# A change to a kernel

A Trainium2 kernel in Tile. Each change is traced through the code before it is run; then its result is given, and at the end why.

## The inputs

From the reference program:

~~~python
D_MODEL = 1024
BATCH = 1
SEQ = 1024
DEPTH = 1
HEAD_DIM = 64
N_ATTN_HEADS = 16
D_ATTN = N_ATTN_HEADS * HEAD_DIM
N_RWKV_HEADS = D_MODEL // HEAD_DIM
D_RWKV = N_RWKV_HEADS * HEAD_DIM
ROPE_DIM = HEAD_DIM // 4
ROPE_THETA = 500000.0
DILATED_GROUPS = ((128, 1), (512, 4), (2048, 16))
BLOCK = 128
DECAY_LORA = 64
ICLR_LORA = 64
GATE_LORA = 128
D_FF = -(-8 * D_MODEL // (3 * 256)) * 256
RMS_EPS = 1e-6
GN_EPS = 64e-5
N_BRANCHES = 2
D_SHIFTED = 3 * D_RWKV + DECAY_LORA + ICLR_LORA + GATE_LORA
D_IN_PROJ = 3 * D_ATTN + D_SHIFTED + N_BRANCHES * D_MODEL
kernel_name = "hybrid_dilated_attn_rwkv7_block"
_drawn_inputs = setup_inputs
def setup_inputs(seed: int = 0) -> dict:
    key = jax.random.key(seed)
    ks = jax.random.split(key, 22)
    f32 = jnp.float32
    L = DEPTH
    def nrm(k, shape, scale):
        return jax.random.normal(k, shape, f32) * scale
    return {
        "x": nrm(ks[0], (BATCH, SEQ, D_MODEL), 1.0),
        "norm_mix_g": 1.0 + nrm(ks[1], (L, D_MODEL), 0.02),
        "w_in": nrm(ks[2], (L, D_MODEL, D_IN_PROJ), D_MODEL ** -0.5),
        "shift_mu": jax.random.uniform(ks[3], (L, D_SHIFTED), f32),
        "decay_w0": jax.random.uniform(ks[4], (L, D_RWKV), f32, -6.0, 1.0),
        "decay_w2": nrm(ks[5], (L, DECAY_LORA, D_RWKV), 0.1 * DECAY_LORA ** -0.5),
        "iclr_a0": nrm(ks[6], (L, D_RWKV), 0.1),
        "iclr_a2": nrm(ks[7], (L, ICLR_LORA, D_RWKV), 0.1 * ICLR_LORA ** -0.5),
        "gate_g2": nrm(ks[8], (L, GATE_LORA, D_RWKV), GATE_LORA ** -0.5),
        "k_k": 0.85 + nrm(ks[9], (L, D_RWKV), 0.02),
        "k_a": 1.0 + nrm(ks[10], (L, D_RWKV), 0.02),
        "r_k": nrm(ks[11], (L, N_RWKV_HEADS, HEAD_DIM), 0.1),
        "ln_x_w": 1.0 + nrm(ks[12], (L, D_RWKV), 0.02),
        "ln_x_b": nrm(ks[13], (L, D_RWKV), 0.02),
        "proj_attn": nrm(ks[14], (L, D_ATTN, D_MODEL), D_ATTN ** -0.5),
        "proj_rwkv": nrm(ks[15], (L, D_RWKV, D_MODEL), D_RWKV ** -0.5),
        "w_out": nrm(ks[16], (L, D_MODEL, D_MODEL), D_MODEL ** -0.5),
        "norm_ffn_g": 1.0 + nrm(ks[17], (L, D_MODEL), 0.02),
        "ffn_w_gate": nrm(ks[18], (L, D_MODEL, D_FF), D_MODEL ** -0.5),
        "ffn_w_up": nrm(ks[19], (L, D_MODEL, D_FF), D_MODEL ** -0.5),
        "ffn_w_down": nrm(ks[20], (L, D_FF, D_MODEL), D_FF ** -0.5),
        "norm_final_g": 1.0 + nrm(ks[21], (D_MODEL,), 0.02),
    }
def setup_inputs(seed=0):
    import zlib
    import numpy as np
    out = dict(_drawn_inputs(seed))
    spreads = {}
    factors = {'norm_mix_g': 4.18,
     'decay_w2': 64.0,
     'iclr_a0': 4.132,
     'iclr_a2': 4.331,
     'k_k': 200.0,
     'k_a': 8.0,
     'ln_x_w': 200.0,
     'ln_x_b': 200.0,
     'norm_ffn_g': 31.512,
     'norm_final_g': 20.729}
    for name, (base, spread) in spreads.items():
        noise = np.random.default_rng([zlib.crc32(name.encode()), seed]).standard_normal(out[name].shape)
        drawn = base * np.exp(spread * noise) if base else spread * noise
        out[name] = __import__('jax').numpy.asarray(drawn.astype(out[name].dtype))
    for name, factor in factors.items():
        out[name] = (out[name] * factor).astype(out[name].dtype)
    return out
~~~

## The kernel

This version passes the check below. Parts that the changes do not touch are left out, as marked.

~~~python
from contextlib import ExitStack
import numpy as np
import concourse.bass as bass
import concourse.tile as tile
from concourse import mybir
from concourse.masks import make_identity
F32 = mybir.dt.float32
F32R = mybir.dt.float32r
BF16 = mybir.dt.bfloat16
AF = mybir.ActivationFunctionType
ALU = mybir.AluOpType
PSUM = bass.MemoryType.PSUM
P = 128
S = 1024
DM = 1024
KT = DM // P
NH = 16
HD = 64
NPAIR = NH // 2
HALF = 512
# ... lines 21 to 26 stand in the diff
SOFT = 24 + 4 * LAG + 16
EG = 1.0
S0 = 0.3
S1 = 0.7
SE = 0.6
PB = (4, 4)
GATES = ((), {2: (0,), 4: (1,), 6: (2,), 8: (3,), 10: (4, 5), 11: (6, 7), 12: (8, 9), 13: (10, 11), 14: (12, 13), 15: (14,)}, {7: (15,)})
DECAY = float(np.exp(np.float64(-0.5)))
C_K, C_V, C_SH, C_LORA, C_GLO, C_GA, C_GB = 1024, 2048, 3072, 6144, 6272, 6400, 7424
def host_constants():
    half = 8
    inv = np.float32(500000.0) ** (-np.arange(half, dtype=np.float32) * np.float32(2.0 / 16))
    ang = np.arange(S, dtype=np.float32)[:, None] * inv.astype(np.float32)[None, :]
    cos, sin = np.cos(ang).astype(np.float32).T, np.sin(ang).astype(np.float32).T
    rc = np.ones((P, S), np.float32)
    rs = np.zeros((P, S), np.float32)
# ... lines 43 to 48 left out
    d = 7 * P + np.arange(P)[:, None] - np.arange(S)[None, :]
# ... lines 50 to 67 left out
        "c_blk16": np.kron(np.ones((2, 1)), np.kron(np.eye(4), np.ones((16, 1)))).astype(np.float32),
        "c_reset": np.ascontiguousarray(reset),
    }
VECS = [
    ("norm_mix_g", 0, 8), ("shift_mu", 8, 26), ("decay_w0", 34, 8), ("iclr_a0", 42, 8),
    ("k_k", 50, 8), ("k_a", 58, 8), ("r_k", 66, 8), ("ln_x_w", 74, 8), ("ln_x_b", 82, 8),
    ("norm_ffn_g", 90, 8),
# ... lines 75 to 80 stand in the diff
def mixed(*jobs):
    live = [[g, (e - s) / n, s + 0.5 * (e - s) / n] for g, n, s, e in jobs]
    while live:
        j = min(live, key=lambda j: j[2])
        j[2] += j[1]
        try:
# ... lines 87 to 91 left out
def run(*jobs, first_only=False):
    n = jobs[0][1]
    for g in mixed(*jobs):
        if g is jobs[0][0]:
# ... lines 96 to 98 left out
class K:
# ... lines 100 to 108 left out
    def setup(self, n0):
        nc, a = self.nc, self.a
        self.xt = [n0.tile([P, DM], F32, tag="xt", name=f"xt{i}", bufs=8) for i in range(8)]
        for i in range(4):
            nc.sync.dma_start(self.xt[i], a["x"][0, i * P : (i + 1) * P, :])
        self.ident = self.const.tile([P, P], F32, name="ident")
        make_identity(nc, self.ident)
# ... lines 116 to 120 left out
        self.oka = self.const.tile([P, 8], F32, name="oka")
        nc.scalar.preload_act_table_set("sqrt_and_others")
        for names, eng in ((VECS[:1], nc.sync), (VECS[1:], nc.gpsimd)):
            rows = self.wp.tile([P, P], F32, tag="wraw", name=f"rows{len(names)}", bufs=3)
            nc.vector.memset(rows, 0.0)
            for n, o, c in names:
                src = a[n].rearrange("l (c p) -> (l c) p", p=P) if n != "r_k" else a[n].rearrange(
# ... lines 128 to 140 left out
    def v(self, name, i):
        o = V0[name] + i
        return self.vec[:, o : o + 1]
    def rstd(self, pool, src, name):
        nc = self.nc
        junk = pool.tile([P, DM], F32, tag="nj", name=f"nj_{name}", bufs=1)
        st = pool.tile([P, 2], F32, tag="nst", name=f"nst_{name}", bufs=4)
        nc.scalar.activation(junk, src, AF.Square, accum_out=st[:, 0:1])
# ... lines 149 to 164 left out
    def weights(self, src, name, lo_eng=None, pools=None):
        nc = self.nc
        src = src.rearrange("(k p) m -> p k m", p=P)
        out = []
        n = KT // 2
        for i in range(2):
            raw = self.wp.tile([P, n, P], F32, tag="wraw", name=f"wr_{name}_{i}", bufs=3)
            nc.sync.dma_start(raw, src[:, i * n : (i + 1) * n, :])
            whi, wlo = (pl.tile([P, n, P], F32R, tag=tag, name=f"w{x}_{name}_{i}", bufs=b)
                        for x, (pl, tag, b) in zip("hl", (pools,) * 2 if pools else ((self.wp, "whi", 3), (self.wp, "wlo", 3))))
            nc.scalar.copy(whi, raw)
# ... lines 176 to 198 left out
    def gemm_both(self, w, act, name, psum):
        nc = self.nc
        pgs = [psum.tile([P, HALF], F32, tag="g", name=f"pg_{name}_{u}") for u in range(2)]
        n = 3 * KT
        i = 0
        for k, (whi, wlo) in enumerate(w):
            for lw, x in ((whi, 0), (whi, 1), (wlo, 0)):
                for u in range(2):
                    nc.tensor.matmul(pgs[u], lw, act[u][x][:, k, :], start=(i == 0), stop=(i == n - 1),
# ... lines 208 to 224 stand in the diff
        with tc.tile_pool(name="n0", bufs=1) as pool, tc.tile_pool(name="n0p", bufs=3, space=PSUM) as ps:
            self.setup(pool)
            for half in range(2):
                xs = []
                for j in range(4):
                    i = half * 4 + j
                    xt = self.xt[i]
                    r = self.rstd(pool, xt, f"x{i}")
                    nc.vector.tensor_scalar(out=xt, in0=xt, scalar1=r, scalar2=None, op0=ALU.mult)
                    xs.append(xt)
                self.h.append(self.act("h", half))
                self.to_features(xs, self.h[half], half, "norm_mix_g", ps)
    def attention(self, oa, fill, ob, pb):
        nc, tc, a = self.nc, self.tc, self.a
        with ExitStack() as ctx:
            pool = lambda n, b, **k: ctx.enter_context(tc.tile_pool(name=n, bufs=b, reuse_waits="tile", **k))
            cp, self.sb = pool("ac", 1), pool("asb", 2)
            self.ps = pool("aps", 2, space=PSUM)
            self.rope = cp.tile([P, 2, S], F32, name="rope")
            nc.sync.dma_start(self.rope, a["c_rope"].rearrange("p (i s) -> p i s", i=2))
            self.nbias = cp.tile([P, S], F32, name="nbias")
            nc.sync.dma_start(self.nbias, a["c_bias"])
            self.qsw = [cp.tile([P, HALF], F32, name=f"qsw{i}") for i in range(2)]
            for q in self.qsw:
                nc.gpsimd.memset(q, 0.0)
            self.nsw, self.stk, self.vt, self.probs, self.ob = 0, {}, {}, {}, {}
# ... lines 251 to 262 left out
    def attn_gemm(self, pr):
        nc, sb, ps, h = self.nc, self.sb, self.ps, self.h
# ... lines 265 to 267 left out
        def put():
            if late:
                u, t = late.pop()
                pt = ps.tile([P, HALF], F32, tag="pt", name=f"ptv{pr}_{u}", bufs=2)
                for j in range(4):
                    nc.tensor.transpose(pt[:, j * P : (j + 1) * P], t[:, j * P : (j + 1) * P], self.ident)
                pv = pt.rearrange("p (j x d) -> p j x d", j=4, x=2)
                dst = vt[:, 4 * u : 4 * u + 4]
# ... lines 276 to 295 left out
    def attn_qk(self, pr, kind, off):
        nc, sb, h, stk = self.nc, self.sb, self.h, self.stk
        w_in = self.a["w_in"][0]
        w = self.weights(w_in[:, off + pr * P : off + (pr + 1) * P], f"{kind}{pr}", nc.gpsimd)
        for u in range(2):
# ... lines 301 to 315 left out
            for hh in range(2):
                A, B = hh * HD, (1 - hh) * HD
                st = sb.tile([P, HALF], F32R, tag=f"st{kind}{hh}", name=f"st_{nm}_{hh}",
# ... lines 319 to 330 left out
    def attn_scores(self, pr, g, hh):
        nc, sb, ps, nbias, stk = self.nc, self.sb, self.ps, self.nbias, self.stk
        nm = f"{pr}_{g}_{hh}"
        probs = self.probs[pr, g, hh] = []
        for j in range(4):
# ... lines 336 to 341 left out
            last = None
            for b in range(g + 1):
                n = min(HALF, nk - b * HALF)
                sc = ps.tile([P, HALF], F32, tag="sc", name=f"sc{nm}_{j}_{b}", bufs=3)
                kk = stk[pr, "k", hh, b][:, :n]
# ... lines 347 to 349 left out
                nc.vector.tensor_tensor_reduce(
                    out=pb[:, b * HALF : b * HALF + n], in0=sc[:, :n], in1=nbias[:, bo : bo + n],
                    scale=1.0, scalar=(3.0e38 if last is None else last), op0=ALU.add, op1=ALU.min,
                    accum_out=mn[:, b : b + 1])
                last = mn[:, b : b + 1]
# ... lines 355 to 362 left out
    def attn_values(self, pr, g, hh, oa):
        nc, sb, ps = self.nc, self.sb, self.ps
        nm = f"{pr}_{g}_{hh}"
        probs, vt = self.probs[pr, g, hh], self.vt[pr]
        if hh == 0:
            self.ob[g] = sb.tile([P, HALF], F32, tag="ob", name=f"ob{pr}_{g}", bufs=2)
        ob = self.ob[g]
# ... lines 370 to 376 left out
                pt = ps.tile([P, HALF], F32, tag="pt", name=f"pt{nm}_{kb}", bufs=2)
# ... lines 378 to 390 left out
        A = hh * HD
        nc.scalar.copy(ob[A : A + HD], po[HD:P])
        nc.vector.tensor_tensor(out=ob[A : A + HD], in0=po[0:HD], in1=ob[A : A + HD], op=ALU.add)
        if hh == 1:
            nc.sync.dma_start(oa[pr * P : (pr + 1) * P, g * HALF : (g + 1) * HALF], ob)
    def attn_soft(self, pr, oa):
        for i, (g, hh) in enumerate(UNITS):
# ... lines 398 to 408 left out
    def shifted(self, sb, pg, i, u, prev, tag, nm, bufs):
# ... lines 410 to 415 left out
        nc.scalar.activation(tmp[:, 1:], pg, AF.Copy, scale=self.v("shift_mu", i))
        xm = sb.tile([P, HALF], F32, tag=tag, name=f"xm_{nm}", bufs=bufs)
        nc.vector.scalar_tensor_tensor(out=xm, in0=pg, scalar=self.omu[:, i : i + 1], in1=tmp[:, 0:HALF],
                                       op0=ALU.mult, op1=ALU.add)
        return xm, tmp
    def lora(self, sd, ad, gd):
        nc, a, h, sb = self.nc, self.a, self.h, self.rb
        w_in = a["w_in"][0]
        R = (slice(0, HD), slice(HD, P))
        w2, g2 = (sb.tile([P, DM], F32, tag="uv", name=n, bufs=2) for n in ("w2", "g2"))
# ... lines 426 to 432 stand in the diff
            for B in R:
                nc.scalar.copy(whh[B, i, :], w2[A])
            nc.vector.tensor_tensor(out=wll[A], in0=w2[A], in1=whh[A, i, :], op=ALU.subtract)
        nc.scalar.copy(ghi, g2)
        nc.vector.tensor_tensor(out=glo, in0=g2, in1=ghi, op=ALU.subtract)
        la, gl = [], []
        for dst, nm, c0, i, tag in ((la, "lora", C_LORA, 24, "rk"), (gl, "glo", C_GLO, 25, "tt")):
            w = self.w_lora if dst is la else self.weights(w_in[:, c0 : c0 + P], nm)
            prev = None
# ... lines 442 to 448 stand in the diff
                        nc.scalar.copy(x2[A, j, :], xm[A])
                        nc.vector.tensor_tensor(out=x2[B, j, :], in0=xm[A], in1=x2[A, j, :], op=ALU.subtract)
                else:
                    nc.scalar.activation(xm, xm, AF.Sigmoid)
                    nc.scalar.copy(x2[:, 0, :], xm)
                    nc.vector.tensor_tensor(out=x2[:, 1, :], in0=xm, in1=x2[:, 0, :], op=ALU.subtract)
                dst.append(x2)
                yield
        n = 0
        for pr in range(NPAIR):
            ms = slice(pr * P, (pr + 1) * P)
            for u in range(2):
                cs = slice(u * HALF, (u + 1) * HALF)
                x, y = la[u], gl[u]
                for kind, dst, bias, parts in (
                    ("w", sd, "decay_w0", ((whh[:, 0, ms], x[:, 0, :]), (wll[R[0], ms], x[R[0], 0, :]))),
                    ("a", ad, "iclr_a0", ((whh[:, 1, ms], x[:, 1, :]), (wll[R[1], ms], x[R[1], 1, :]))),
                    ("g", gd, None, ((ghi[:, ms], y[:, 0, :]), (ghi[:, ms], y[:, 1, :]), (glo[:, ms], y[:, 0, :]))),
                ):
                    pg = self.rp.tile([P, HALF], F32, tag=("pm", "lv", "pm", "st")[n % 4], name=f"pl{kind}{pr}_{u}",
# ... lines 469 to 471 left out
                    t = sb.tile([P, HALF], F32, tag=("am", "gg", "sy", "sg")[n % 4], name=f"lt{kind}{pr}_{u}", bufs=1)
                    if bias:
                        self.last_sigmoid = nc.scalar.activation(t, pg, AF.Sigmoid, bias=self.v(bias, pr))
                    else:
                        nc.vector.tensor_copy(t, pg)
                    nc.sync.dma_start(dst[ms, cs], t)
                    n += 1
                yield
    def rwkv(self, sd, ad, gd, ob, first, fill):
        nc, tc, a = self.nc, self.tc, self.a
        with ExitStack() as ctx:
            pool = lambda n, b, **k: ctx.enter_context(tc.tile_pool(name=n, bufs=b, reuse_waits="tile", **k))
            self.rc, self.rb = pool("rc", 1), pool("rb", 1)
            self.rp = pool("rp", 1, space=PSUM)
# ... lines 486 to 489 left out
            self.off16 = self.rc.tile([P, L], F32, name="off16")
# ... lines 491 to 493 left out
            nc.sync.dma_start(self.off16, a["c_off16"])
            nc.vector.tensor_copy(self.bones, self.cent)
            nc.vector.scalar_tensor_tensor(out=self.cent, in0=self.cent, scalar=-1.0 / HD, in1=self.ident,
                                           op0=ALU.mult, op1=ALU.add)
            self.blk16 = self.rc.tile([P, 4], F32, name="blk16")
            nc.sync.dma_start(self.blk16, a["c_blk16"])
            self.td, self.tdt = (self.rc.tile([P, NCH, L], F32, name=n) for n in ("td", "tdt"))
            self.d2 = [self.dram.tile([2, 2 * NCH * 65 * L], F32, name=f"d2_{i}") for i in range(2)]
            nc.gpsimd.memset(self.td, 0.0)
            zero = self.td.rearrange("p c s -> p (c s)")
            for d in self.d2:
                for i in range(2):
                    flat = d[i].rearrange("(p f) -> p f", p=P)
                    nc.sync.dma_start(flat[:, :HALF], zero)
                    nc.sync.dma_start(flat[:, HALF:], zero[:, : flat.shape[1] - HALF])
            self.xm, self.svs, self.unit, self.feat, self.py, self.rk = {}, {}, {}, {}, {}, {}
            self.xd = {x: self.dram.tile([DM, S], F32, name=f"xd{x}") for x in "rkv"}
            dd = (sd, ad)
            N = 2 * NPAIR
            gates = lambda ms: [self.gate_gemm(m) for m in ms]
            pres, bons, outs, feats = {}, {}, {}, {}
            run((chain_of([self.lora(sd, ad, gd), self.rwkv_gemm([(0, "k"), (1, "k")])]), 1, 0.0, 1.0))
            with tc.issue_after(self.last_sigmoid.ins):
                pre = nc.scalar.preload_act_table_set("natural_log_exp_and_others")
            with tc.issue_after(pre.ins):
                run((self.rwkv_feat(0, dd, "k"), 4, 0.1, 0.5), (self.rwkv_pre(0), 12, 0.6, 1.0),
# ... lines 520 to 526 stand in the diff
                f = [self.rwkv_gemm(later[:k])] if later else []
                nf = 9 * min(k, len(later))
                later = later[k:]
                ms = fill.get(n, ())
                f += gates(ms)
                nf += 9 * len(ms)
                pres[n + 1], bons[n + 1] = self.rwkv_pre(n + 1), self.rwkv_bonus(n + 1)
                feats[n + 2], outs[n] = self.rwkv_feat(n + 2, dd), self.rwkv_out(n, gd, ob)
                own = {"last": pres.get(n), "pre": pres[n + 1] if n + 1 < N else None, "bonus": bons[n + 1] if n + 1 < N else None,
# ... lines 536 to 539 left out
    ALONG = (("last", "pre"), ("pre",), ("pre",), ("pre", "out"), ("out", "pre"), ("pre",), ("pre", "feat"),
             ("pre", "feat"), ("feat",), ("pre", "feat"), ("pre", "bonus"), ("pre", "bonus"))
    def unit_steps(self, n, own):
        chain = self.rwkv_chain(n)
        for along in self.ALONG:
            next(chain, None)
            for x in along:
                if own[x] is not None:
                    next(own[x], None)
            yield
    def rwkv_gemm(self, tiles):
        nc, a, sb = self.nc, self.a, self.rb
        h = self.h
        for pr, kind in tiles:
# ... lines 554 to 557 left out
            for u in range(2):
                pg = yield from self.gemm_steps(w, h, u, f"s{kind}{pr}")
                xm, prev = self.shifted(sb, pg, i0 + pr, u, prev, "xs", f"{kind}{pr}_{u}", 1)
                nc.sync.dma_start(self.xd[kind][pr * P : (pr + 1) * P, u * HALF : (u + 1) * HALF], xm)
                yield
    def gate_gemm(self, m):
        nc = self.nc
        c0 = C_GA + m * P
        w = self.weights(self.a["w_in"][0][:, c0 : c0 + P], f"sg{m}", nc.gpsimd)
        for u in range(2):
            pg = yield from self.gemm_steps(w, self.h, u, f"sg{m}")
            t = self.wp.tile([P, HALF], F32, tag="sh", name=f"gt{m}_{u}", bufs=2)
            nc.scalar.copy(t, pg)
            nc.sync.dma_start(self.gates[m * P : (m + 1) * P, u * HALF : (u + 1) * HALF], t)
            yield
    def head_parts(self, src, nm):
        nc, sb = self.nc, self.rb
        hi = sb.tile([P, HALF], F32R, tag="hsh", name=f"hsh_{nm}", bufs=1)
        lo = sb.tile([P, HALF], F32R, tag="hsl", name=f"hsl_{nm}", bufs=1)
        nc.scalar.copy(hi, src)
        nc.vector.tensor_tensor(out=lo, in0=src, in1=hi, op=ALU.subtract)
        return hi, lo
    def head_sums(self, parts, nm):
        nc = self.nc
        hi, lo = parts
        pss = self.rp.tile([P, HALF], F32, tag="st", name=f"pm{nm}", bufs=1)
# ... lines 584 to 586 left out
    def rsqrt(self, x, nm):
        nc, sb = self.nc, self.rb
        y = sb.tile([P, HALF], F32, tag="hsh", name=f"rq_{nm}", bufs=1)
        t = sb.tile([P, HALF], F32, tag="hsl", name=f"rt_{nm}", bufs=1)
        nc.scalar.activation(y, x, AF.Ln)
        nc.scalar.activation(y, y, AF.Exp, scale=-0.5)
        nc.scalar.activation(t, y, AF.Square)
# ... lines 594 to 625 stand in the diff
        pt = f("pt", 3, [P, NCH, L + 1])
        V.memset(pt[:, :, 0:1], 1.0)
        A_.activation(pt[:, :, 1:], ch(sg), AF.Exp, scale=-DECAY)
        pi = f("pi", 2)
        A_.activation(pi, sg, AF.Exp, scale=DECAY)
        yield
        sq = f("sq")
        for x, c in enumerate(xs):
            A_.activation(sq[:, c], k[:, c], AF.Square, scale=col("k_k", x))
        parts = self.head_parts(sq, f"ss_{nm}")
        yield
        pss = self.head_sums(parts, f"ss_{nm}")
        TS(out=sq, in0=pss, scalar1=1e-24, scalar2=None, op0=ALU.max)
        yield
        self.rsqrt(sq, f"ss_{nm}")
        kk = f("kk", 2)
        for x, c in enumerate(xs):
            STT(out=kk[:, c], in0=k[:, c], scalar=col("k_k", x), in1=sq[:, c], op0=ALU.mult, op1=ALU.mult)
# ... lines 644 to 650 stand in the diff
        yield
# ... lines 652 to 728 stand in the diff
               in1=t16[:, j : j + 1, :m_].broadcast_to([L, n_, m_]), op=ALU.mult)
            TT(out=t16[:, j + 1 :, :m_], in0=t16[:, j + 1 :, :m_], in1=tm[:, :n_, :m_], op=ALU.add)
            if j in (4, 9):
                yield
        V.tensor_copy(tp[:, 1], t16.rearrange("p i j -> p j i"))
# ... lines 734 to 749 stand in the diff
        ta = f("a16", 1, [P, NCH, 32])
        Q = [slice(32 * i, 32 * i + 32) for i in range(4)]
        pw = lv("ta", [P, NCH, 32])
        for c in range(NCH):
            for hh in range(2):
                R = Q[2 * hh]
                T_.matmul(pw[R, c, :], tdt[R, c, 0:32], wt[R, c, 0:32], start=True, stop=True)
        for hh in range(2):
            R = Q[2 * hh]
# ... lines 759 to 765 stand in the diff
        w2 = f("w2", 1, [P, NCH, 32])
        pw = lv("w2", [P, NCH, 32])
# ... lines 768 to 774 stand in the diff
        pw = lv("t2", [P, NCH, 32])
        for c in range(NCH):
            for hh in range(2):
                R, R1 = Q[2 * hh], Q[2 * hh + 1]
                T_.matmul(pw[R, c, :], w2[R1, c, :], tt[R1, c, 32:64], start=True, stop=True)
        for hh in range(2):
# ... lines 781 to 792 stand in the diff
        pb = self.head_sums(parts, f"bonus_{nm}")
        V.tensor_tensor(out=rk, in0=pb, in1=v, op=ALU.mult)
# ... lines 795 to 857 stand in the diff
        yield
        pvr = self.head_sums(parts, f"var_{nm}")
# ... lines 860 to 871 stand in the diff
        for u, (hi, lo) in enumerate(halves):
            for k in range(KT):
                pool, tag, b = bufs[n % len(bufs)]
                n += 1
                raw = pool.tile([P, HALF], F32, tag=tag, name=f"or{src.tensor.name}{u}_{k}", bufs=b)
                nc.sync.dma_start(raw, src[k * P : (k + 1) * P, u * HALF : (u + 1) * HALF])
                nc.scalar.copy(hi[:, k, :], raw)
# ... lines 879 to 881 left out
    def proj_rwkv(self, ob, pb):
        nc = self.nc
        act = [self.act("ob", u) for u in range(2)]
        yield from self.load_act(ob, act, ((self.wp, "wraw", 3), (self.sb, "rt", 2)))
        for m in range(KT):
            ms = slice(m * P, (m + 1) * P)
# ... lines 888 to 894 left out
    def merge(self, x1, oa, pb, rest):
        nc, tc, a = self.nc, self.tc, self.a
        NQ = 4
        W = DM // NQ
        wq = []
        def w_quarter(pool, q):
            hi, lo = (pool.tile([P, KT, W], F32R, tag=x, name=f"wo{x}{q}") for x in ("woh", "wol"))
            for k in range(0, KT, 2):
                raw = self.wp.tile([P, 2, W], F32, tag="wraw", name=f"wor{q}_{k}", bufs=3)
                src = a["w_out"][0][k * P : (k + 2) * P, q * W : (q + 1) * W]
                nc.sync.dma_start(raw, src.rearrange("(k p) m -> p k m", p=P))
                nc.scalar.copy(hi[:, k : k + 2, :], raw)
# ... lines 907 to 911 left out
        with pool("woa", 1) as wa, pool("mgq", 2, space=PSUM) as ps:
            with pool("mg", 2) as sb, pool("oa", 1) as op, ExitStack() as pctx:
# ... lines 914 to 921 left out
                for m in range(KT):
# ... lines 923 to 929 left out
                    for u in range(2):
                        cs = slice(u * HALF, (u + 1) * HALF)
                        sa, sg = (sb.tile([P, HALF], F32, tag=x, name=f"{x}{m}_{u}") for x in ("sga", "sgb"))
# ... lines 933 to 947 left out
            with pool("wob", NQ - 1) as wb:
                for q in range(1, NQ):
                    w_quarter(wb, q)
                for q, (whi, wlo) in enumerate(wq):
                    for i in range(8):
# ... lines 953 to 960 left out
                        dst = x1[:, i, q * W : (q + 1) * W]
                        nc.vector.tensor_tensor(out=dst, in0=pt, in1=dst, op=ALU.add)
    def second_norm(self, rp, x1):
        tc, nc = self.tc, self.nc
        acts, raws = [], {}
        with tc.tile_pool(name="n2", bufs=1, side="right", reuse_waits="tile") as pool, \
                tc.tile_pool(name="n2p", bufs=3, space=PSUM, side="right", reuse_waits="tile") as ps:
            for half in range(2):
                xs = []
                for j in range(4):
                    i = half * 4 + j
                    r = self.rstd(pool, x1[:, i, :], f"y{i}")
                    xt = pool.tile([P, DM], F32, tag="xt", name=f"yt{i}", bufs=5)
# ... lines 974 to 994 left out
    def second_sums(self, xp, sp4, s3, acts, raws, ss):
        nc = self.nc
        H = KT // 2
# ... lines 998 to 1013 left out
    def split(self, src, hi, lo, eng=None):
        nc = self.nc
        nc.scalar.copy(hi, src)
        (eng or nc.vector).tensor_tensor(out=lo, in0=src, in1=hi, op=ALU.subtract)
    def ffn(self, xp, x1, out):
        nc, tc, a = self.nc, self.tc, self.a
        V, T_ = nc.vector, nc.tensor
        TT = V.tensor_tensor
        NP = NF // 2
        H = KT // 2
# ... lines 1024 to 1028 left out
        TI = {"T1": 0, "T3": 1, "T4": 2, "T2": 3}
        wdn = a["ffn_w_down"][0]
        def down_raw(p, j, home):
# ... lines 1032 to 1035 left out
            if wn in TI:
                src = td[j][TI[wn]]
            else:
                r0, c0 = 2 * j + (wn[1] == "2"), int(wn[2] == "2")
                src = wdn[r0 * P : (r0 + 1) * P, c0 * HALF : (c0 + 1) * HALF]
# ... lines 1041 to 1043 left out
        with ExitStack() as ctx:
# ... lines 1045 to 1050 left out
            rp = [rpool.tile([P, n, HALF], F32, name=f"a{n}") for n in (H, KT)][::-1]
            acts, raws = self.second_norm(rp, x1)
            sb = ctx.enter_context(pool("ff", 1, side="right"))
            ps = ctx.enter_context(pool("ffq", 6, space=PSUM))
# ... lines 1055 to 1065 left out
            def down_sums(j):
                w = sw.tile([P, 2, 2, HALF], F32, tag="wr", name=f"wd{j}", bufs=4)
                src = a["ffn_w_down"][0][2 * j * P : (2 * j + 2) * P, :]
# ... lines 1069 to 1076 left out
            def load(j):
                r = {}
                for kind, name in (("g", "ffn_w_gate"), ("u", "ffn_w_up")):
                    t = r[kind] = sw.tile([P, KT, 2, P], F32, tag="wr", name=f"w{kind}{j}", bufs=4)
                    src = a[name][0][:, 2 * j * P : (2 * j + 2) * P]
# ... lines 1082 to 1086 left out
            for x in range(2):
# ... lines 1088 to 1090 left out
                for u in range(2):
# ... lines 1092 to 1094 left out
                    pu = self.gemm(wu, acts, u, f"fu{x}")
# ... lines 1096 to 1109 left out
            A = {"A11": of(acts[0], k0), "A12": of(acts[0], k1), "A22": of(acts[1], k1), "S3": of(acts[1], k0),
                 "S1": two(s12, k0), "S2": two(s12, k1), "S4": two(sp4, k0)}
            finish(0, f)
            ORDER = (("A11", "B11", "a"), ("S2", "T2", "b"), ("A12", "B21", "a"), ("S3", "T3", "c"), ("S1", "T1", "d"),
# ... lines 1114 to 1117 left out
            def prep(j, p, kind):
# ... lines 1119 to 1140 left out
                src = {"B11": b11, "B21": b21, "B22": b22, "T1": t1, "T2": t2, "T3": b12, "T4": t2}[ORDER[p][1]]
# ... lines 1142 to 1325 left out
~~~

## The check

Each version is built for the chip and then run in the instruction-level simulator with its race detector on. The run must end, and the outputs must be finite and agree with the reference within bounds. A version can fail by a data race, a semaphore race, a deadlock, NaN or inf, wrong values, a read of memory that it has not written, or a refusal by the build. The simulator fills memory that was never written with NaN and refuses most reads of bytes that still belong to an earlier tile. Tile gives a tile its slot at its first write; tiles of one tag take their slots in the order in which the code first writes them, while other ready work may be reordered; a deadlock over slots is found when the kernel is built.

## Change 1, to the kernel above

~~~diff
--- before.py
+++ after.py
@@ -21,6 +21,10 @@
 NF = 2816 // P
 L = 64
 NCH = HALF // L
+UP = 2
+UW = HALF // UP
+NC = NCH // UP
+NQ = S // UW
 NEG = -1.0e30
 UNITS = ((0, 0), (1, 0), (0, 1), (1, 1))
 LAG = 2
@@ -75,6 +79,8 @@
 ]
 V0 = {n: o for n, o, _ in VECS}
 NV = 98
+def by_pair(t):
+    return t.rearrange("p (x t) -> p x t", x=UP)
 def chain_of(gens):
     for g in gens:
         yield from g
@@ -208,17 +214,6 @@
                                      skip_group_check=True)
                 i += 1
         return pgs
-    def traced(self):
-        return self.nc.cur_bb.bb.instructions
-    def in_order(self, start, engines):
-        last = {}
-        for i in list(self.traced()[start:]):
-            if i.engine in engines:
-                if i.engine in last:
-                    self.tc.add_manual_dep(
-                        i, last[i.engine].name,
-                        mybir.DependencyInfo(mybir.DependencyClass.NoSync, mybir.DependencyReason.DATA), reason="in order")
-                last[i.engine] = i
     def first_norm(self):
         nc, tc = self.nc, self.tc
         self.h = []
@@ -426,7 +421,7 @@
         nc.sync.dma_start(w2[R[0]], a["decay_w2"][0])
         nc.sync.dma_start(w2[R[1]], a["iclr_a2"][0])
         nc.sync.dma_start(g2, a["gate_g2"][0])
-        whh = sb.tile([P, 2, DM], F32R, tag="ab", name="whh", bufs=2)
+        whh = sb.tile([P, 2, DM], F32R, tag="g", name="whh", bufs=2)
         wll = sb.tile([P, DM], F32R, tag="bk", name="wll", bufs=1)
         ghi, glo = (sb.tile([P, DM], F32R, tag="bkt", name=n, bufs=2) for n in ("ghi", "glo"))
         for i, A in enumerate(R):
@@ -442,7 +437,7 @@
             for u in range(2):
                 pg = yield from self.gemm_steps(w, h, u, nm)
                 xm, prev = self.shifted(sb, pg, i, u, prev, tag, f"{nm}{u}", 2)
-                x2 = sb.tile([P, 2, HALF], F32R, tag=("aab" if dst is la else "sv"), name=f"{nm}x{u}", bufs=2)
+                x2 = sb.tile([P, 2, HALF], F32R, tag=("ar" if dst is la else "sv"), name=f"{nm}x{u}", bufs=2)
                 if dst is la:
                     nc.scalar.activation(xm[R[0]], xm[R[0]], AF.Tanh)
                     for j, (A, B) in enumerate((R, R[::-1])):
@@ -520,7 +515,6 @@
                     (self.rwkv_feat(1, dd), 4, 0.7, 0.85), (self.rwkv_bonus(0), 2, 0.85, 1.0),
                     (self.rwkv_gemm([(0, "r"), (0, "v"), (1, "r"), (1, "v")]), 36, 0.0, 0.6),
                     (chain_of(gates(first)), 9 * len(first) + 1, 0.6, 1.0))
-            start = len(self.traced())
             later = [(q + i, x) for q in range(2, NPAIR, 2) for i, x in ((0, "k"), (1, "k"), (0, "r"), (0, "v"), (1, "r"), (1, "v"))]
             for n in range(N):
                 k = 3 if n < 2 else 1 + n % 2
@@ -594,32 +588,26 @@
         nc.vector.scalar_tensor_tensor(out=t, in0=x, scalar=-0.5, in1=t, op0=ALU.mult, op1=ALU.mult)
         nc.vector.scalar_tensor_tensor(out=x, in0=t, scalar=1.5, in1=y, op0=ALU.add, op1=ALU.mult)
     def block_of(self, d, n):
-        pp, qd = n // 4, n % 4
-        W = HALF // 2
-        return d[2 * pp * P : (2 * pp + 2) * P, qd * W : (qd + 1) * W].rearrange("(x p) t -> p x t", x=2)
+        pp, qd = n // NQ, n % NQ
+        return d[UP * pp * P : UP * (pp + 1) * P, qd * UW : (qd + 1) * UW].rearrange("(x p) t -> p x t", x=UP)
     def loaded(self, n, kinds):
         for x in kinds:
             t = self.xm[x, n] = self.rb.tile([P, HALF], F32, tag=f"xm{x}", name=f"xm{x}_{n}", bufs=2)
-            self.nc.sync.dma_start(t.rearrange("p (x t) -> p x t", x=2), self.block_of(self.xd[x], n))
+            self.nc.sync.dma_start(by_pair(t), self.block_of(self.xd[x], n))
     def rwkv_feat(self, n, dd, kinds="krv"):
-        nc, sb, ps = self.nc, self.rb, self.rp
-        V, A_, T_ = nc.vector, nc.scalar, nc.tensor
-        pp, qd = n // 4, n % 4
-        nm = f"{pp}_{qd}"
-        src = lambda d: self.block_of(d, n)
+        nc, sb = self.nc, self.rb
+        V, A_ = nc.vector, nc.scalar
+        pp = n // NQ
+        nm = f"{pp}_{n % NQ}"
         f = lambda tag, bufs=1, shape=None: sb.tile(shape or [P, HALF], F32, tag=tag, name=f"{tag}_{nm}", bufs=bufs)
-        pm = lambda n, shape=None: ps.tile(shape or [P, HALF], F32, tag="pm", name=f"pm{n}_{nm}", bufs=2)
-        H0, H1 = slice(0, L), slice(L, P)
-        heads = ((0, H0, H1), (1, H1, H0))
-        col = lambda n, x: self.v(n, 2 * pp + x)
+        col = lambda n, x: self.v(n, UP * pp + x)
         ch = lambda t: t.rearrange("p (c t) -> p c t", t=L)
         TT, STT, TS = V.tensor_tensor, V.scalar_tensor_tensor, V.tensor_scalar
         sd, ad = dd
         sg, at = f("sg"), f("at", 2)
-        xs = (slice(0, HALF // 2), slice(HALF // 2, HALF))
-        halves = lambda t: t.rearrange("p (x t) -> p x t", x=2)
-        nc.sync.dma_start(halves(sg), src(sd))
-        nc.sync.dma_start(halves(at), src(ad))
+        xs = [slice(x * UW, (x + 1) * UW) for x in range(UP)]
+        nc.sync.dma_start(by_pair(sg), self.block_of(sd, n))
+        nc.sync.dma_start(by_pair(at), self.block_of(ad, n))
         self.loaded(n, kinds)
         k = self.xm["k", n]
         V.tensor_tensor_scan(sg, self.reset, sg, 0.0, op0=ALU.mult, op1=ALU.add)
@@ -644,7 +632,7 @@
         ka = sq
         for x, c in enumerate(xs):
             A_.activation(ka[:, c], at[:, c], AF.Identity, scale=col("k_a", x),
-                          bias=self.oka[:, 2 * pp + x : 2 * pp + x + 1])
+                          bias=self.oka[:, UP * pp + x : UP * pp + x + 1])
         TT(out=k, in0=k, in1=ka, op=ALU.mult)
         TT(out=at, in0=at, in1=kk, op=ALU.mult)
         self.feat[n] = (pt, pi, kk, at)
@@ -652,77 +640,72 @@
     def rwkv_pre(self, n):
         nc, sb, ps = self.nc, self.rb, self.rp
         V, A_, T_ = nc.vector, nc.scalar, nc.tensor
-        pp, qd = n // 4, n % 4
-        nm = f"{pp}_{qd}"
+        nm = f"{n // NQ}_{n % NQ}"
         f = lambda tag, bufs=1, shape=None: sb.tile(shape or [P, HALF], F32, tag=tag, name=f"{tag}_{nm}", bufs=bufs)
         pm = lambda n, shape=None: ps.tile(shape or [P, HALF], F32, tag="pm", name=f"pm{n}_{nm}", bufs=2)
         H0, H1 = slice(0, L), slice(L, P)
-        heads = ((0, H0, H1), (1, H1, H0))
+        heads = ((0, H0), (1, H1))
         ch = lambda t: t.rearrange("p (c t) -> p c t", t=L)
+        flat = lambda t: t.rearrange("p i t -> p (i t)")
         TT, STT = V.tensor_tensor, V.scalar_tensor_tensor
         lv = lambda n, shape, tag="lv": ps.tile(shape, F32, tag=tag, name=f"lv{n}_{nm}", bufs=1)
         pt, pi, kk, at = self.feat[n]
         self.loaded(n, [x for x in "rv" if (x, n) not in self.xm])
         r, k, v = (self.xm[x, n] for x in "rkv")
-        ab = f("ab", 2, [P, NCH, 2, 2, L])
+        ar = f("ar", 2, [P, NCH, 2, L])
         bk = f("bk", 1, [P, NCH, 2, L])
-        for hh, A, _ in heads:
-            STT(out=ab[A, :, hh, 0, :], in0=ch(kk)[A], scalar=-1.0, in1=pt[A, :, 0:L], op0=ALU.mult, op1=ALU.mult)
-            TT(out=ab[A, :, hh, 1, :], in0=ch(r)[A], in1=pt[A, :, 1:], op=ALU.mult)
-            TT(out=bk[A, :, hh, :], in0=ch(at)[A], in1=ch(pi)[A], op=ALU.mult)
-            TT(out=bk[A, :, 1 - hh, :], in0=ch(k)[A], in1=ch(pi)[A], op=ALU.mult)
-            yield
+        STT(out=ar[:, :, 0, :], in0=ch(kk), scalar=-1.0, in1=pt[:, :, 0:L], op0=ALU.mult, op1=ALU.mult)
+        TT(out=bk[:, :, 0, :], in0=ch(at), in1=ch(pi), op=ALU.mult)
+        yield
+        TT(out=bk[:, :, 1, :], in0=ch(k), in1=ch(pi), op=ALU.mult)
+        TT(out=ar[:, :, 1, :], in0=ch(r), in1=pt[:, :, 1:], op=ALU.mult)
+        yield
         d1 = self.dram.tile([NCH, 65 * P], F32, tag="d1", name=f"d1_{nm}", bufs=2)
-        aab = f("aab", 2, [P, NCH, 2, L])
+        g = f("g", 2, [P, NCH, 2, 2, L])
         for q in range(2):
             q4 = slice(4 * q, 4 * q + 4)
             gs = [pm(f"g{q}{hh}", [P, 4, P]) for hh in range(2)]
-            for hh, A, _ in heads:
-                for j in range(4):
-                    T_.matmul(gs[hh][:, j, :], bk[A, 4 * q + j].rearrange("p i t -> p (i t)"),
-                              ab[A, 4 * q + j, hh].rearrange("p i t -> p (i t)"), start=True, stop=True)
+            for j in range(4):
+                for hh, A in heads:
+                    T_.matmul(gs[hh][:, j, :], flat(bk[A, 4 * q + j]), flat(ar[A, 4 * q + j]), start=True, stop=True)
             m4 = self.gmask.unsqueeze(1).broadcast_to([P, 4, P])
-            for hh, A, B in heads:
-                TT(out=aab[A, q4].rearrange("p j i t -> p j (i t)"), in0=gs[hh][A], in1=m4[A], op=ALU.mult)
-                dst = ab[B, q4, hh].rearrange("p j i t -> p j (i t)")
-                A_.copy(dst, gs[hh][B])
-                nc.gpsimd.tensor_tensor(out=dst, in0=dst, in1=m4[B], op=ALU.mult)
+            for hh, A in heads:
+                TT(out=g[:, q4, hh].rearrange("p j i t -> p j (i t)"), in0=gs[hh], in1=m4, op=ALU.mult)
             if q == 0:
                 yield
-        for hh, A, _ in heads:
-            o = hh * 65 * L
-            nc.sync.dma_start(d1[:, o : o + L * L].rearrange("c (s t) -> s c t", t=L), aab[A, :, 0, :])
+        mats = lambda d: d.rearrange("c (h x) -> h c x", h=2)[:, :, : L * L]
+        for hh, A in heads:
+            nc.sync.dma_start(mats(d1)[hh].rearrange("c (s t) -> s c t", t=L), g[H0, :, hh, 0, :])
         a16 = f("a16", 1, [L, 16, 16])
         diag = lambda d: bass.AP(tensor=d.tensor, offset=d.offset, ap=[[65 * 16, L], [L, 16], [1, 16]])
         nc.sync.dma_start(a16, diag(d1))
+        aa = f("aa", 1, [P, NCH, L])
+        for hh, A in heads:
+            nc.sync.dma_start(aa[A], mats(d1)[hh].rearrange("c (s t) -> s c t", t=L))
         yield
         bkt = f("bkt", 2, [P, NCH, P])
         for b in range(2):
             pk = pm(f"bk{b}", [P, 4, P])
             for x in range(4):
-                T_.transpose(pk[:, x, :], bk[:, 4 * b + x].rearrange("p i t -> p (i t)"), self.ident)
+                T_.transpose(pk[:, x, :], flat(bk[:, 4 * b + x]), self.ident)
             A_.copy(bkt[:, 4 * b : 4 * b + 4, :], pk)
-        sv = sb.tile([P, NCH, 2, L], F32, tag="sv", name=f"sv_{nm}", bufs=2)
-        self.svs[n] = sv
-        if qd == 0:
-            nc.gpsimd.memset(sv[0:L, 0::4, 0, :], 0.0)
-            nc.gpsimd.memset(sv[L:P, 0::4, 1, :], 0.0)
+        st = sb.tile([P, NCH, L], F32, tag="sv", name=f"st_{nm}", bufs=2)
+        self.svs[n] = st
+        if n % NQ == 0:
+            nc.gpsimd.memset(st[:, 0::NC, :], 0.0)
         uv = f("uv", 2, [P, NCH, 2, L])
         pv = pm("vt", [P, 4, 2, L])
         for q in range(4):
             T_.matmul(pv[:, q].rearrange("p h d -> p (h d)"), v[:, q * P : (q + 1) * P], self.cent, start=True, stop=True)
         for par, src in ((0, H0), (1, H1)):
-            for hh, _, B in heads:
-                A_.copy(sv[B, par::2, hh, :], pv[src, :, hh, :])
-                A_.copy(uv[B, par::2, hh, :], pv[src, :, hh, :])
-        am = f("am", 1, [P, NCH, L])
-        nc.gpsimd.tensor_tensor(out=am, in0=aab[:, :, 0, :],
-                                in1=self.off16.unsqueeze(1).broadcast_to([P, NCH, L]), op=ALU.mult)
+            A_.copy(uv[H1, par::2], pv[src])
         yield
         tp, tm = f("t16", 1, [L, 2, 16, 16]), f("t16m", 1, [L, 16, 16])
         t16 = tp[:, 0]
         nc.gpsimd.memset(t16, 0.0)
         nc.gpsimd.memset(t16.rearrange("p i j -> p (i j)")[:, ::17], 1.0)
+        am = f("am", 1, [P, NCH, L])
+        nc.gpsimd.tensor_tensor(out=am, in0=aa, in1=self.off16.unsqueeze(1).broadcast_to([P, NCH, L]), op=ALU.mult)
         for j in range(15):
             n_, m_ = 15 - j, j + 1
             TT(out=tm[:, :n_, :m_], in0=a16[:, j, j + 1 :].unsqueeze(2).broadcast_to([L, n_, m_]),
@@ -734,16 +717,16 @@
         td, tdt, d2 = self.td, self.tdt, self.d2[n % 2]
         for i, dst in enumerate((td, tdt)):
             nc.sync.dma_start(diag(d2[i]), tp[:, i])
-            mats = d2[i].rearrange("(c h x) -> h c x", h=2, x=65 * L)[:, :, : L * L]
-            for hh, A, _ in heads:
-                nc.sync.dma_start(dst[A], mats[hh].rearrange("c (s t) -> s c t", t=L))
+            m2 = mats(d2[i].rearrange("(c x) -> c x", c=NCH))
+            for hh, A in heads:
+                nc.sync.dma_start(dst[A], m2[hh].rearrange("c (s t) -> s c t", t=L))
         yield
         wt = am
         tt = f("tt", 2, [P, NCH, L])
-        self.unit[n] = dict(ab=ab, aab=aab, tt=tt, sv=sv, uv=uv, bkt=bkt, pt=pt)
+        self.unit[n] = dict(ar=ar, g=g, tt=tt, st=st, uv=uv, bkt=bkt, pt=pt)
         pw = lv("w", [P, NCH, L])
         for c in range(NCH):
-            for hh, A, _ in heads:
+            for hh, A in heads:
                 T_.matmul(pw[A, c, :], am[A, c, :], td[A, c, :], start=True, stop=True)
         A_.copy(wt, pw)
         yield
@@ -759,7 +742,7 @@
             TT(out=ta[R], in0=pw[R], in1=td[R, :, 0:32], op=ALU.add)
         pw = lv("tt", [P, NCH, L], "st")
         for c in range(NCH):
-            for hh, A, _ in heads:
+            for hh, A in heads:
                 T_.matmul(pw[A, c, :], wt[A, c, :], tdt[A, c, :], start=True, stop=True)
         TT(out=tt, in0=pw, in1=tdt, op=ALU.add)
         yield
@@ -768,7 +751,7 @@
         for c in range(NCH):
             for hh in range(2):
                 R, R1 = Q[2 * hh], Q[2 * hh + 1]
-                T_.matmul(pw[R1, c, :], aab[R, c, 0, 32:64], ta[R, c, :], start=True, stop=True)
+                T_.matmul(pw[R1, c, :], aa[R, c, 32:64], ta[R, c, :], start=True, stop=True)
         for hh in range(2):
             A_.copy(w2[Q[2 * hh + 1]], pw[Q[2 * hh + 1]])
         yield
@@ -781,12 +764,12 @@
             A_.copy(tt[Q[2 * hh], :, 32:64], pw[Q[2 * hh]])
     def rwkv_bonus(self, n):
         V = self.nc.vector
-        nm = f"{n // 4}_{n % 4}"
+        nm = f"{n // NQ}_{n % NQ}"
         r, k, v = (self.xm[x, n] for x in "rkv")
         rk = self.rk[n] = self.rb.tile([P, HALF], F32, tag="rk", name=f"rk_{nm}", bufs=2)
-        for x in range(2):
-            c = slice(x * HALF // 2, (x + 1) * HALF // 2)
-            V.scalar_tensor_tensor(out=rk[:, c], in0=r[:, c], scalar=self.v("r_k", 2 * (n // 4) + x), in1=k[:, c],
+        for x in range(UP):
+            c = slice(x * UW, (x + 1) * UW)
+            V.scalar_tensor_tensor(out=rk[:, c], in0=r[:, c], scalar=self.v("r_k", UP * (n // NQ) + x), in1=k[:, c],
                                    op0=ALU.mult, op1=ALU.mult)
         parts = self.head_parts(rk, f"bonus_{nm}")
         yield
@@ -795,63 +778,58 @@
     def rwkv_chain(self, n):
         nc, sb, ps = self.nc, self.rb, self.rp
         V, A_, T_ = nc.vector, nc.scalar, nc.tensor
-        pp, qd = n // 4, n % 4
-        nm = f"{pp}_{qd}"
+        qd = n % NQ
+        nm = f"{n // NQ}_{qd}"
         H0, H1 = slice(0, L), slice(L, P)
-        heads = ((0, H0, H1), (1, H1, H0))
-        ab, aab, tt, sv, uv, bkt, pt = (self.unit[n][x] for x in "ab aab tt sv uv bkt pt".split())
+        heads = ((0, H0), (1, H1))
+        ar, g, tt, st, uv, bkt, pt = (self.unit[n][x] for x in "ar g tt st uv bkt pt".split())
         py = self.py[n] = ps.tile([P, HALF], F32, tag="py", name=f"py_{nm}", bufs=1)
-        cp = lambda n: ps.tile([P, 2, L], F32, tag="ch", name=f"ch{n}_{nm}", bufs=1)
-        NC = NCH // 2
+        cp = lambda n, shape: ps.tile(shape, F32, tag="ch", name=f"ch{n}_{nm}", bufs=1)
         def outputs(part):
             for c in range(NCH):
-                for hh, A, _ in heads:
+                for hh, A in heads:
                     y = py[A, c * L : c * L + L]
                     if part == 0:
-                        T_.matmul(y, sv[:, c, hh, :], ab[:, c, hh, 1, :], start=(c == 0), stop=False, skip_group_check=True)
+                        T_.matmul(y, st[A, c, :], ar[A, c, 1, :], start=(c == 0), stop=False, skip_group_check=True)
                     else:
-                        T_.matmul(y, uv[A, c, hh, :], aab[A, c, 1, :], start=False, stop=(c == NCH - 1),
+                        T_.matmul(y, uv[:, c, hh, :], g[:, c, hh, 1, :], start=False, stop=(c == NCH - 1),
                                   skip_group_check=True)
         for c in range(NC):
-            both = [(x, x * NC + c) for x in range(2)]
-            px = cp(f"x{c}")
-            for x, cx in both:
-                for hh, A, _ in heads:
-                    T_.matmul(px[A, x, :], ab[:, cx, hh, 0, :], sv[:, cx, hh, :], start=True, stop=True)
-            xt = sb.tile([P, 2, L], F32, tag="xt", name=f"xt_{nm}", bufs=1)
+            every = [(x, x * NC + c, hh, A) for x in range(UP) for hh, A in heads]
+            px = cp(f"x{c}", [P, UP, L])
+            for x, cx, hh, A in every:
+                T_.matmul(px[A, x, :], g[H1, cx, hh, 0, :], uv[H1, cx, hh, :], start=True, stop=False)
+                T_.matmul(px[A, x, :], ar[A, cx, 0, :], st[A, cx, :], start=False, stop=True)
+            xt = sb.tile([P, UP, L], F32, tag="xt", name=f"xt_{nm}", bufs=1)
             A_.copy(xt, px)
             if c == NC - 1:
                 outputs(0)
             yield
-            pu = cp(f"u{c}")
-            for x, cx in both:
-                for hh, A, _ in heads:
-                    T_.matmul(pu[A, x, :], tt[A, cx, :], xt[A, x, :], start=True, stop=True)
-            V.tensor_copy(uv[H0, c::NC, 0, :], pu[H0])
-            A_.copy(uv[H1, c::NC, 1, :], pu[H1])
+            pu = cp(f"u{c}", [L, UP, 2, L])
+            for x, cx, hh, A in every:
+                T_.matmul(pu[:, x, hh, :], tt[A, cx, :], xt[A, x, :], start=True, stop=True)
+            V.tensor_copy(uv[H0, c::NC, 0, :], pu[:, :, 0, :])
+            A_.copy(uv[H0, c::NC, 1, :], pu[:, :, 1, :])
             yield
-            if not (qd == 3 and c == NC - 1):
-                pd = cp(f"d{c}")
-                for x, cx in both:
-                    for hh, A, _ in heads:
-                        T_.matmul(pd[A, x, :], self.ident[:, A], sv[:, cx, hh, :], start=True, stop=False)
-                        T_.matmul(pd[A, x, :], bkt[:, cx, A], uv[:, cx, hh, :], start=False, stop=True)
-                nsv, c1 = (sv, c + 1) if c < NC - 1 else (self.svs[n + 1], 0)
-                V.tensor_tensor(out=nsv[H0, c1::NC, 0, :], in0=pd[H0],
-                                in1=pt[H0, c::NC, L : L + 1].broadcast_to([L, 2, L]), op=ALU.mult)
-                for x, cx in both:
-                    A_.activation(nsv[H1, x * NC + c1, 1, :], pd[H1, x, :], AF.Copy, scale=pt[H1, cx, L : L + 1])
+            if not (qd == NQ - 1 and c == NC - 1):
+                pd = cp(f"d{c}", [P, UP, L])
+                for x, cx, hh, A in every:
+                    T_.matmul(pd[A, x, :], self.ident[:, A], st[:, cx, :], start=True, stop=False)
+                    T_.matmul(pd[A, x, :], bkt[:, cx, A], uv[:, cx, hh, :], start=False, stop=True)
+                nst, c1 = (st, c + 1) if c < NC - 1 else (self.svs[n + 1], 0)
+                V.tensor_tensor(out=nst[:, c1::NC, :], in0=pd,
+                                in1=pt[:, c::NC, L : L + 1].broadcast_to([P, UP, L]), op=ALU.mult)
             if c == NC - 1:
                 outputs(1)
             yield
     def rwkv_out(self, n, gd, ob):
         nc, sb = self.nc, self.rb
         A_, TT = nc.scalar, nc.vector.tensor_tensor
-        nm = f"{n // 4}_{n % 4}"
-        col = lambda v, x: self.v(v, 2 * (n // 4) + x)
+        nm = f"{n // NQ}_{n % NQ}"
+        col = lambda v, x: self.v(v, UP * (n // NQ) + x)
         py, rk = self.py[n], self.rk[n]
         gt = sb.tile([P, HALF], F32, tag="gg", name=f"gg_{nm}", bufs=1)
-        nc.sync.dma_start(gt.rearrange("p (x t) -> p x t", x=2), self.block_of(gd, n))
+        nc.sync.dma_start(by_pair(gt), self.block_of(gd, n))
         sq = sb.tile([P, HALF], F32, tag="sy", name=f"sy_{nm}", bufs=1)
         A_.activation(sq, py, AF.Square)
         parts = self.head_parts(sq, f"var_{nm}")
@@ -860,12 +838,12 @@
         A_.activation(sq, pvr, AF.Identity, scale=1.0 / HD, bias=self.eps[:, 1:2])
         self.rsqrt(sq, f"var_{nm}")
         TT(out=sq, in0=py, in1=sq, op=ALU.mult)
-        for x in range(2):
-            c = slice(x * HALF // 2, (x + 1) * HALF // 2)
+        for x in range(UP):
+            c = slice(x * UW, (x + 1) * UW)
             A_.activation(sq[:, c], sq[:, c], AF.Identity, scale=col("ln_x_w", x), bias=col("ln_x_b", x))
         TT(out=sq, in0=sq, in1=rk, op=ALU.add)
         TT(out=sq, in0=sq, in1=gt, op=ALU.mult)
-        nc.sync.dma_start(self.block_of(ob, n), sq.rearrange("p (x t) -> p x t", x=2))
+        nc.sync.dma_start(self.block_of(ob, n), by_pair(sq))
     def load_act(self, src, halves, bufs):
         nc = self.nc
         n = 0
~~~

### Trace

1. The hunks in order.
- Constants `UP = 2`, `UW = 256`, `NC = 4`, a module-level `NQ = 4`, and the helper `by_pair`.
- `traced`, `in_order` and `start = len(self.traced())` are removed.
- `lora`: `whh` moves from tag "ab" to "g", and `x2` from "aab" to "ar".
- `block_of`, `loaded`, `rwkv_feat`, `rwkv_bonus`, `rwkv_out`: literals become constants.
- `rwkv_pre`: `ab` [P,8,2,2,64] becomes `ar` [P,8,2,64], and `aab` becomes `g` [P,8,2,2,64]. The `gs` matmuls swap loop order. `aa` is new, loaded from `d1`. `sv` becomes `st` [P,8,64]. The `uv` copies are merged, and `am` is built from `aa`.
- `rwkv_chain`: `px` is now two matmuls per slice. `pu` becomes [64,2,2,64]. `pd`, `nst` and `outputs` get new operands. All use PSUM tags "ch" and "py".

2. Constants. `UW = 512 // 2 = 256`, `NC = 8 // 2 = 4`, `NQ = 1024 // 256 = 4`, equal to the old literals. `merge` sets its own local `NQ = 4`. For n = 5, `block_of` gives pp = 1, qd = 1, rows 256:512, columns 256:512, as before. No call of `in_order` appears in the printed lines; lines 536 to 539 are left out.

3. Tags and space. "g" in `rb` holds `whh` (2·1024·4 = 8 KiB) and `g` (8·2·2·64·4 = 8 KiB), both with bufs=2, the size of old "ab". "ar" holds two `x2` of 4 KiB, then `ar` of 4 KiB. Only `aa` adds space, 2 KiB. `lora` is run out before `rwkv_pre(0)`. `g` of unit n+1 is written while chain n reads `g` of unit n, which is two live tiles in two slots. `aa` has one slot and is read only inside its own `rwkv_pre`. The slot counts suffice.

4. `gs` and `g`. `bk[:, :, 0]` is b and `bk[:, :, 1]` is k for both heads, so `gs[hh]` rows 0:64 are b tokens, rows 64:128 are k tokens, and columns are (a, r). The two heads are different row tiles, but they write `gs[0]` and `gs[1]`, two live "pm" tiles in two banks, so the loop swap makes no bank clash. The mask is `m4` over all 128 rows. The old code applied `m4[A]` with b rows at H0 for head 0 and at H1 for head 1, so both halves of `gmask` must already serve b rows and k rows alike. Both q trips write chunks 0:4 and 4:8 for both hh, which covers `g` fully.

5. `d1` and `aa`. Each row of `d1` has 65·128 = 8320 elements. `mats` splits it into h = 2 parts of 4160 = 65·64 and keeps 4096, the old offset `hh * 65 * L`. `g[H0, :, hh, 0, :]` is the b-by-a block of head hh. `aa[A]` reads back exactly those 4096 elements per chunk after the write, onto head hh's partitions, the layout of the old `aab[A, :, 0, :]`. `am` and the `w2` matmul read `aa` after that load, under Tile's tracking of the DRAM tile. `m2` on `d2[i]` gives 2·8·4160 / 8 = 8320 per chunk, the same view.

6. `uv` and `st`. `uv[H1, par::2]` is [64,4,2,64] and so is `pv[src]`; par 0 and 1 cover all eight chunks of V on H1. `uv[H0, c::NC]` is written in trip c before `pd` reads `uv[:, cx, hh, :]`. `outputs(1)` reads all chunks after the copy of c = 3. `st` chunks 0 and 4 come from the memset (qd = 0) or from `nst[:, 0::4]` of the previous unit. Chunks 1,5 / 2,6 / 3,7 come from trips 0, 1, 2. `pd` reads `st[:, cx, :]` on all 128 partitions, all written by the full-width memset or `nst` write. `bkt[:, cx, A]` has rows (b tokens, k tokens) against `uv` rows (U, V), for both heads. No unwritten read appears.

7. Does `pu` put two row tiles in one bank? `pu = cp(f"u{c}", [L, UP, 2, L])` is one tile of 2·2·64·4 = 1 KiB on partitions 0:64, one bank, quadrants 0 and 1. In trip c = 0 of unit 0, `every` yields:
- x=0, hh=0: `tt[H0, 0]`, `xt[H0, 0]`, row tile 0:64, writes `pu[:, 0, 0, :]`.
- x=0, hh=1: `tt[H1, 0]`, `xt[H1, 0]`, row tile 64:128, writes `pu[:, 0, 1, :]`.
Both outputs lie on partitions 0:64 of the same bank, back to back, 64 columns each. The old code wrote `pu[A, x, :]`, so head 1 landed in quadrants 2 and 3 and never shared a quadrant with head 0. The Trainium skill, page "PSUM — Partial Sum Buffer", states that different row tiles cannot access one bank at the same time, that software must synchronise them, and that such writes into one bank and quadrant raise the collision error from four columns up. Tile gives two TensorE instructions queue order only, and no line between these matmuls adds a wait. This is a PSUM bank conflict.

8. The same question for `px`, which comes earlier in the trip. For hh = 0, the first matmul reads `g[H1, ...]` and `uv[H1, ...]` (row tile 64:128) into `px[H0, x, :]` with start=True. The next reads `ar[H0]` and `st[H0]` (row tile 0:64) into the same bytes with start=False. These are two row tiles writing one bank and the same quadrants with nothing but queue order between them. The old code used one K = 128 matmul here. The Trainium skill, page "TensorE: Matmul & The Clock Gate", describes matmuls on distinct row groups as running concurrently, a few nanoseconds apart. For hh = 1 both matmuls use rows 64:128 and do not clash. The conflict for head 0 comes at n = 0, c = 0, x = 0.

9. Written-bits. In `px` and `pd` each group is closed before the next start=True clears its quadrants, and data stays. In `py`, c = 0 clears the bits per head on its own quadrants, and c = 1..7 overwrite fresh columns. Part 1 then adds where part 0 set bits. The "ch" starts fall in another bank. Part 0 row tiles H0 and H1 write different quadrants. The arithmetic agrees with the old form: X = Aak·V + A·S, Y = S·r + [U;V]·g.

10. Engine neighbours. `V.tensor_copy` and `A_.copy` now read `pu` in the same bank and quadrants; Tile serialises two engines on one bank within a tensor. The full-width `TT` and `STT` lines have SBUF inputs starting at partition 0. GpSimd touches only SBUF (`st`, `am`, `aa`).

11. Weighing. Layout, coverage, slots and values hold. Two places write one PSUM bank and quadrant from different row tiles without a wait, on every trip: `px` for head 0 (step 8), met first, then `pu` (step 7). The program has this pattern on every schedule. The version is expected to fail as a PSUM bank conflict between TensorE writes, reported as a race; a refusal at build for the same pair is the lesser possibility.

Verdict before the run: it fails with a data race (chance of passing: 17 in 100).

### Result

The version failed with a data race.

~~~text
PsumBankConflict: PSUM bank conflict (core 0): PE WRITE(chx0_0_0_1580) and the earlier PE WRITE(chx0_0_0_1580) both use PSUM bank 7, partitions 0-31, and nothing orders them: the earlier instruction is PE instruction #606 and engine PE is only synchronized with PE instructions through #600. PSUM collision: two Tensor Engine matmuls from different row tiles (stationary operands at SBUF partitions 64 and 0, tiling mode 64x64) write the same PSUM bank quadrant (partitions 0-63 and 0-63) without ordering. The PE array runs different row tiles of one tiling mode concurrently; on trn2 this is NRT error 1004 (PSUM_COLLISION) at 4 or more fp32 columns per matmul and silently wrong sums at 1-2 columns.
Prior Instruction I-1581 :  PE Matmult wait:S[Activation_49]>=138 out=[dt.float32@chx0_0_0_1580_set:[[128, 64], [1, 64]]] in=[dt.float32@uv_0_0_1377_set+65536:[[1024, 64], [1, 64]], dt.float32@g_0_0_1314_set+131072:[[2048, 64], [1, 64]]] start_tensor_calc=True stop_tensor_calc=False tile_size=(64, 64) tile_position=(64, 0) 
Current Instruction I-1582 :  PE Matmult out=[dt.float32@chx0_0_0_1580_set:[[128, 64], [1, 64]]] in=[dt.float32@st_0_0_1375_set:[[512, 64], [1, 64]], dt.float32@ar_0_0_1307_set:[[1024, 64], [1, 64]]] start_tensor_calc=False stop_tensor_calc=True tile_size=(64, 64) tile_position=(0, 0) 
~~~

## Trying a fix

Step 8 found this fault: the pair on `chx0_0_0_1580`, I-1581 (row tile 64, `g`/`uv`) and I-1582 (row tile 0, `st`/`ar`), share bank 7 unordered. Step 7's `pu` is the same slip. Each needs its row tiles separated by an evacuation wait.

~~~diff
--- before.py
+++ after.py
@@ -797,18 +797,24 @@
         for c in range(NC):
             every = [(x, x * NC + c, hh, A) for x in range(UP) for hh, A in heads]
+            xt = sb.tile([P, UP, L], F32, tag="xt", name=f"xt_{nm}", bufs=1)
+            pa = cp(f"v{c}", [P, UP, L])
+            for x, cx, hh, A in every:
+                T_.matmul(pa[A, x, :], g[H1, cx, hh, 0, :], uv[H1, cx, hh, :], start=True, stop=True)
+            A_.copy(xt, pa)
             px = cp(f"x{c}", [P, UP, L])
             for x, cx, hh, A in every:
-                T_.matmul(px[A, x, :], g[H1, cx, hh, 0, :], uv[H1, cx, hh, :], start=True, stop=False)
-                T_.matmul(px[A, x, :], ar[A, cx, 0, :], st[A, cx, :], start=False, stop=True)
-            xt = sb.tile([P, UP, L], F32, tag="xt", name=f"xt_{nm}", bufs=1)
-            A_.copy(xt, px)
+                T_.matmul(px[A, x, :], ar[A, cx, 0, :], st[A, cx, :], start=True, stop=True)
+            V.tensor_tensor(out=xt, in0=px, in1=xt, op=ALU.add)
             if c == NC - 1:
                 outputs(0)
             yield
-            pu = cp(f"u{c}", [L, UP, 2, L])
-            for x, cx, hh, A in every:
-                T_.matmul(pu[:, x, hh, :], tt[A, cx, :], xt[A, x, :], start=True, stop=True)
-            V.tensor_copy(uv[H0, c::NC, 0, :], pu[:, :, 0, :])
-            A_.copy(uv[H0, c::NC, 1, :], pu[:, :, 1, :])
+            for hh, A in heads:
+                pu = cp(f"u{c}{hh}", [L, UP, L])
+                for x in range(UP):
+                    T_.matmul(pu[:, x, :], tt[A, x * NC + c, :], xt[A, x, :], start=True, stop=True)
+                if hh == 0:
+                    V.tensor_copy(uv[H0, c::NC, hh, :], pu)
+                else:
+                    A_.copy(uv[H0, c::NC, hh, :], pu)
             yield
             if not (qd == NQ - 1 and c == NC - 1):
~~~

Tag "ch" has one slot, so `px` waits for the copy of `pa`, and the second `pu` for the copy of the first. Within each tile, every quadrant then receives a single row tile, and no PSUM space is added. `xt` holds the same sum, rounded once more. The risk is a second fault hidden behind the first, in the new layouts or in `outputs`; their recounted coverage and bank use make a pass likely. Chance of passing: 81 in 100.

The patched version passed the check.

The pass confirms the edits to `px` and to `pu` together, though neither was run alone and the patched version was not run on a chip. It cures the fault: the two row tiles now write with a copy between them. "Each needs its row tiles separated by an evacuation wait" is too strong, as separate banks would also serve. The patch gives up the shared accumulation group in `px` and the single `pu` tile for both heads.

## Why change 1 failed

Different row tiles of one tiling mode may not write one PSUM bank and quadrant without synchronisation. The message says so, and the Trainium skill, page "PSUM — Partial Sum Buffer", agrees. Before the change one K = 128 matmul served each slice of `px`, and `pu[A, x, :]` kept each head in its own quadrants. The fault would show on a chip too: at 64 columns the message gives error 1004.

The trace in hindsight. The forecast was right, by the right cause. Step 8 decided it, and step 11 ranked `px` ahead of `pu`. The result settles the doubt left there: the build did not refuse the kernel, and the simulator reported the conflict. The clash of step 7 was never reported, since the run stopped at the first; the patched version removes both. Step 2 had to leave callers of `in_order` in left-out lines open. Step 4 inferred the contents of `gmask`, which are not printed, from the old code; the patched version leaves those lines alone and passes.

To carry over. When a change splits a K = 128 matmul into pieces on fewer rows or moves outputs onto shared partitions, list for each PSUM tile the operand start partition and output quadrants of neighbouring matmuls. Two row tiles of one tiling mode writing one bank and quadrant of one tile back to back have only queue order under Tile, even inside one accumulation group.
